# A change to a kernel

A Trainium2 kernel in Tile. Each change is traced through the code before it is run; then its result is given, and at the end why.

## The inputs

From the reference program:

~~~python
D_MODEL = 1024
BATCH = 1
SEQ = 1024
DEPTH = 1
N_META = 16
SSM_WIDTH = D_MODEL // 2
SSM_GROUP = 16
SSM_GROUPS = SSM_WIDTH // SSM_GROUP
SSM_STATE = 64
MLSTM_WIDTH = D_MODEL // 2
MLSTM_HEADS = 4
MLSTM_HEAD_DIM = MLSTM_WIDTH // MLSTM_HEADS
MLSTM_CHUNK = 64
QK_CONV = 4
FFN_DIM = 2816
FFN_CONV = 3
NORM_EPS = 1e-6
PAD_LOG_INPUT_GATE = -1e4
IN_WIDTHS = (SSM_WIDTH, MLSTM_WIDTH, MLSTM_WIDTH, MLSTM_WIDTH, MLSTM_WIDTH, MLSTM_HEADS, MLSTM_HEADS, D_MODEL, D_MODEL)
IN_SPLITS = tuple(int(s) for s in np.cumsum(IN_WIDTHS)[:-1])
N_IN = int(sum(IN_WIDTHS))
HEAD_DIM = 64
D_MIX = D_MODEL
RWKV_WIDTH = D_MIX // 2
ATTN_WIDTH = D_MIX - RWKV_WIDTH
RWKV_HEADS = RWKV_WIDTH // HEAD_DIM
ATTN_HEADS = ATTN_WIDTH // HEAD_DIM
W_LORA = max(32, int(round(1.8 * RWKV_WIDTH ** 0.5 / 32)) * 32)
A_LORA = max(32, int(round(1.8 * RWKV_WIDTH ** 0.5 / 32)) * 32)
G_LORA = max(32, int(round(0.6 * RWKV_WIDTH ** 0.8 / 32)) * 32)
ATTN_COLS = 3 * ATTN_WIDTH
def setup_inputs(seed=0):
    out = dict(first_inputs(seed))
    for name, value in second_inputs(seed + 1).items():
        if name != "x":
            out[name + "_2"] = value
    return out
def setup_inputs(seed=0):
    import zlib
    import numpy as np
    out = dict(_drawn_inputs(seed))
    spreads = {}
    factors = {}
    for name, (base, spread) in spreads.items():
        noise = np.random.default_rng([zlib.crc32(name.encode()), seed]).standard_normal(out[name].shape)
        drawn = base * np.exp(spread * noise) if base else spread * noise
        out[name] = jnp.asarray(drawn.astype(out[name].dtype))
    for name, factor in factors.items():
        out[name] = (out[name] * factor).astype(out[name].dtype)
    return out
~~~

## The kernel

This version passes the check below. Parts that the changes do not touch are left out, as marked.

~~~python
import math
from contextlib import ExitStack, contextmanager
import concourse.bass as bass
import concourse.tile as tile
from concourse import mybir
from concourse._compat import with_exitstack
F32 = mybir.dt.float32
F32R = mybir.dt.float32r
I32 = mybir.dt.int32
AF = mybir.ActivationFunctionType
ALU = mybir.AluOpType
AX = mybir.AxisListType
PSUM = bass.MemoryType.PSUM
DRAM = bass.MemoryType.DRAM
P = 128
D = 1024
KD = 8
NM = 16
T1 = 1040
T2 = 1024
# ... lines 21 to 29 left out
NT = 256
NC = NT // 32
SLOT = 1056
NMM = 3
# ... lines 34 to 43 stand in the diff
        self.const = ctx.enter_context(tc.tile_pool(name="const", bufs=1))
        self.glob = ctx.enter_context(tc.tile_pool(name="glob", bufs=1))
        self.tags = {"XHa": (self.glob, 4), "XHb": (self.glob, 4), "XLa": (self.glob, 4), "XLb": (self.glob, 4), "R": (self.glob, 1), "T": (self.glob, 3)}
        self.wp = ctx.enter_context(tc.tile_pool(name="wp", bufs=2))
        for t in ("wraw", "whi", "wlo"):
            self.tags[t] = (self.wp, 2)
        self.dr = ctx.enter_context(tc.tile_pool(name="dr", bufs=1, space=DRAM))
        self.n, self.sm, self.nsq = 0, None, 2
        self.turn = {"XH": 1, "XL": 1}
    def nm(self, s):
        self.n += 1
        return f"{s}_{self.n}"
    @contextmanager
    def region(self, name, **tags):
        pool = lambda n, b: self.tc.tile_pool(name=n, bufs=b, reuse_waits="tile")
        with pool(name, 1) as p, pool(name + "s", 2) as q, pool(name + "c", 1) as c:
            old = dict(self.tags), self.sm, self.const
            self.sm, self.const = q, c
# ... lines 62 to 67 stand in the diff
    def bank(self, shape, use):
        tag = self.use.get(use, use)
        return self.pp.tile(shape, F32, tag=tag, name=self.nm("p" + use), bufs=NMM if tag == "m" else 1)
    def slot(self, shape, dtype=F32, name="s", tag="S"):
        if tag in self.turn:
            self.turn[tag] ^= 1
            tag += "ab"[self.turn[tag]]
        pool, n = self.tags[tag]
        return pool.tile(shape, dtype, tag=tag, name=self.nm(name), bufs=n)
    def pack(self, sizes, name="pk", tag="S"):
        t = self.slot([P, SLOT], name=name, tag=tag)
        res, o = [], 0
        for n in sizes:
            res.append(t[:, o:o + n])
# ... lines 82 to 84 left out
    def cst(self, shape, dtype=F32, name="c"):
        n = self.nm(name)
        return self.const.tile(shape, dtype, tag=n, name=n)
    def small(self, shape, dtype=F32, tag="t", bufs=None):
        return self.sm.tile(shape, dtype, tag=tag, name=self.nm(tag), bufs=bufs)
    def mm_ps(self, shape):
        return self.bank(shape, "m")
    def q_ps(self, shape):
        if "q" in self.use:
            return self.bank(shape, "q")
        self.nq += 1
        return self.bank(shape, f"x{self.nq % (8 - NMM)}")
    def dram(self, shape, name="d"):
        n = self.nm(name)
        return self.dr.tile(shape, F32, tag=n, name=n)
    def dump(self, name, ap, view=None):
        if name in self.dbg:
            o = self.dbg[name]
            self.nc.sync.dma_start(out=view(o) if view else o, in_=ap)
    def dma(self, out, in_):
        self.nc.sync.dma_start(out=out, in_=in_)
    def tt(self, o, a, b, op, eng=None):
        (eng or self.nc.vector).tensor_tensor(out=o, in0=a, in1=b, op=op)
    def ts(self, o, a, s1, op0, s2=None, op1=None, eng=None):
        kw = {} if op1 is None else {"op1": op1}
        (eng or self.nc.vector).tensor_scalar(out=o, in0=a, scalar1=s1, scalar2=s2, op0=op0, **kw)
    def stt(self, o, a, s, b, op0, op1):
        self.nc.vector.scalar_tensor_tensor(out=o, in0=a, scalar=s, in1=b, op0=op0, op1=op1)
    def act(self, o, a, f, **kw):
        self.nc.scalar.activation(o, a, f, **kw)
    def split(self, src, shape, name="hl", hi_eng="act", tag=("XH", "XL")):
# ... lines 116 to 119 left out
    def split_to(self, hi, lo, src, hi_eng="act"):
        if hi_eng == "act":
            self.nc.scalar.copy(hi, src)
        else:
            self.ts(hi, src, 1.0, ALU.mult, eng=self.nc.gpsimd)
        self.tt(lo, src, hi.bitcast(F32), ALU.subtract)
    def weights(self, segs, gain=None):
        kt = max(k + s.shape[0] // P for s, k, _ in segs)
        m = max(c + s.shape[1] for s, _, c in segs)
        raw = self.wp.tile([P, kt, m], F32, tag="wraw", name=self.nm("wraw"))
# ... lines 130 to 137 left out
    def wcol(self, src, c0, m, gain=None):
# ... lines 139 to 141 left out
        nc.tensor.matmul(ps, a[0], b[0], start=start, stop=False, **kw)
        nc.tensor.matmul(ps, a[0], b[1], start=False, stop=False, **kw)
        nc.tensor.matmul(ps, a[1], b[0], start=False, stop=stop, **kw)
# ... lines 145 to 171 left out
    def more_constants(self):
        nc = self.nc
        self.mpos = self.cst([P, P], name="mpos")
        nc.gpsimd.memset(self.mpos, 0.0)
        nc.gpsimd.affine_select(out=self.mpos, in_=self.mpos, compare_op=ALU.is_ge, fill=-NEG, base=0,
                                pattern=[[1, P]], channel_multiplier=-1)
        self.identr = self.cst([P, P], F32R, name="identr")
        nc.vector.tensor_copy(self.identr, self.ident)
        wq, bq = self.par["w_qk_conv"].rearrange("p (t k) -> p t k", t=4), self.par["b_qk_conv"]
        self.wqk = self.cst([P, 32], name="wqk")
        self.bqk = self.cst([P, 8], name="bqk")
        w = self.wqk.rearrange("p (t k) -> p t k", t=4)
        for k0, s in ((0, 0.5), (4, 0.5 * 128.0 ** -0.5)):
            self.ts(w[:, :, k0:k0 + 4], wq[:, :, k0:k0 + 4], s, ALU.mult)
            self.ts(self.bqk[:, k0:k0 + 4], bq[:, k0:k0 + 4], s, ALU.mult)
    def params(self, specs):
# ... lines 188 to 193 left out
            st = self.wp.tile([P, P], F32, tag="wraw", name=self.nm("pst"))
# ... lines 195 to 209 left out
        for name, src, n in specs:
            if rows + n > P:
                flush()
            group.append((name, src, n))
# ... lines 214 to 221 left out
    def add_sums(self, ps, src, start, stop):
        n, bw = self.blocks(src.shape[1])
        for i in range(n):
            self.nc.tensor.matmul(ps[:bw, i:i + 1], src[:, i * bw:i * bw + bw], self.ones[:, 0:1],
# ... lines 226 to 228 left out
    def rstd(self, ps, w, n, out=None):
        nc = self.nc
        nb, bw = self.blocks(w)
        m, r, t = (self.small([P, 4], tag=f"rst{i}", bufs=2)[:bw, :nb] for i in range(3))
        self.ts(m, ps[:bw, :nb], 1.0 / n, ALU.mult, EPS, ALU.add)
        self.rsqrt_small(r, m, t)
        d = self.slot([P, 4, P], name="rdg", tag="T")[:bw, :nb, :bw]
        self.tt(d, self.ident[:bw, :bw].unsqueeze(1).to_broadcast([bw, nb, bw]), r.unsqueeze(2).to_broadcast([bw, nb, bw]),
                ALU.mult)
        res = self.q_ps([P, w])
        for i in range(nb):
            nc.tensor.matmul(res[:, i * bw:i * bw + bw], self.ones[:bw, :], d[:, i], start=True, stop=True)
        if out is not None:
            nc.scalar.copy(out, res)
        return res
    def square_acc(self, acc, src, j, a, b, scale=1.0):
        if j == 0:
            self.act(acc[:, a:b], src, AF.Square, scale=scale)
        else:
            sq = self.small([P, 512], tag="sq", bufs=self.nsq)[:, :b - a]
# ... lines 249 to 255 stand in the diff
        ps = self.sums_ps()
        self.add_sums(ps, acc[:, a:b], True, True)
        self.rstd(ps, b - a, n, out[:, a:b])
    def load_x(self):
        nc = self.nc
        self.xh = [self.slot([P, T1], F32R, "xh", "XH") for _ in range(KD)]
        self.xl = [self.slot([P, T1], F32R, "xl", "XL") for _ in range(KD)]
        acc = self.slot([P, T1], name="acc")
        nat = []
        for i, (a, b) in enumerate(TOK):
            t = self.slot([P, D], name="xn", tag="Y" if i < 8 else "U")
            src = self.I["meta_tokens"] if i == 0 else self.I["x"][0, a - NM:b - NM, :]
            self.dma(out=t[:b - a, :], in_=src)
            nat.append(t)
        for g in range(3):
            toks = TOK[3 * g:3 * g + 3]
            g0, g1 = toks[0][0], toks[-1][1]
            for k in range(KD):
                ps = self.q_ps([P, g1 - g0])
                for i, (a, b) in enumerate(toks):
# ... lines 276 to 279 left out
                self.tt(l, ps, h.bitcast(F32), ALU.subtract)
                if k == 0:
                    self.act(acc[:, g0:g1], ps, AF.Square)
                else:
                    sq = self.small([P, 512], tag="sq", bufs=self.nsq)[:, :g1 - g0]
                    self.act(sq, ps, AF.Square)
                    self.tt(acc[:, g0:g1], acc[:, g0:g1], sq, ALU.add, eng=nc.gpsimd)
        self.rs = self.slot([P, T1], name="rs", tag="R")
        for a, b in ((0, 416), (416, 832), (832, 1040)):
            self.rstd_chunk(self.rs, acc, a, b, D)
    def spill_x(self):
        self.dx = self.dram([KD, P, T1], "dx")
# ... lines 292 to 295 left out
    def exp_small(self, out, x, shape, tag="S"):
# ... lines 297 to 322 left out
        self.tt(a, ib, rhi.unsqueeze(2).to_broadcast(sh), ALU.mult, eng=g)
        self.tt(b, ib, rlo.unsqueeze(2).to_broadcast(sh), ALU.mult, eng=g)
        self.tt(t, a, b, ALU.add, eng=g)
# ... lines 326 to 329 left out
        self.tt(a, a, b, ALU.add, eng=g)
        self.ts(a, a, 3.1415925, ALU.min, -3.1415925, ALU.max, eng=g)
        self.act(sin, a, AF.Sin, scale=sgn[:, 0:1])
        self.stt(a, a, -1.0, a, ALU.mult, ALU.max)
        self.act(cos, a, AF.Sin, scale=-1.0, bias=self.hpi[:, 0:1])
    def ssm_params(self):
        nc, I, g = self.nc, self.I, self.nc.gpsimd
# ... lines 337 to 345 left out
        ps = self.q_ps([P, 2, G])
# ... lines 347 to 352 left out
        self.dma(out=dt, in_=I["ssm_log_dt"].to_broadcast([P, G]))
# ... lines 354 to 359 left out
        mg, ar, ars = (v9(t) for t in pk[0])
        ais, ain, _ = (v9(t) for t in pk[1])
# ... lines 362 to 401 left out
        b1, b2 = (g16(t) for t in self.pack([512, 512], "b12"))
# ... lines 403 to 408 left out
        self.tt(self.bb, b1, zrb, ALU.mult, eng=g)
        self.tt(bt, b2, zib, ALU.mult, eng=g)
        self.tt(self.bb, self.bb, bt, ALU.add, eng=g)
        self.tt(self.bb2, b2, zrb, ALU.mult, eng=g)
        self.tt(bt, b1, zib, ALU.mult, eng=g)
        self.tt(self.bb2, self.bb2, bt, ALU.subtract, eng=g)
# ... lines 415 to 491 left out
        self.dma(out=du, in_=us)
# ... lines 493 to 511 left out
        self.tt(sw, sw, sin, ALU.mult, eng=g)
        self.tt(z, z, sw, ALU.add, eng=g)
# ... lines 514 to 519 left out
        self.tt(sw, sw, sin, ALU.mult, eng=g)
# ... lines 521 to 531 left out
        self.dma(out=dy, in_=sw)
# ... lines 533 to 549 left out
        self.dma(out=dst[:, F0:], in_=t[:, F0:])
# ... lines 551 to 562 left out
        for _ in range(3):
# ... lines 564 to 570 left out
        ps = self.q_ps([P, 9, 2])
# ... lines 572 to 578 left out
        self.gt = self.small([P, 9, 8], tag="gt", bufs=1)
# ... lines 580 to 610 left out
        self.dma(out=bg, in_=self.I["b_gates"].to_broadcast([P, 8]))
# ... lines 612 to 629 left out
        ps = self.q_ps([P, 2, n])
# ... lines 631 to 664 left out
        self.dma(out=dm.rearrange("n h t -> (n h) t"), in_=mr)
# ... lines 666 to 671 left out
        self.act(floor, floor, AF.Exp, scale=-1.0)
# ... lines 673 to 689 left out
        self.act(th, c, AF.Tanh, scale=0.5 / s)
        self.stt(c, th, 1.0, c, ALU.add, ALU.mult)
        self.dma(out=dst, in_=c)
    def mlstm_head(self, h):
        nc, g = self.nc, self.g
        qT, kT = (self.slot([P, T1], name="qk", tag="U") for _ in range(2))
        self.dma(out=qT, in_=self.dq[0, h])
        self.dma(out=kT, in_=self.dq[1, h])
        mb = self.slot([P, T1], name="mb", tag="T")
        self.dma(out=mb[:, :16], in_=g["dm"][0:1, h, 0:16].to_broadcast([P, 16]))
        self.dma(out=mb[:, 16:].rearrange("p (n t) -> p n t", t=P),
                 in_=g["dm"][1:, h, :].unsqueeze(0).to_broadcast([P, 8, P]))
# ... lines 702 to 709 left out
        self.tt(qs, qs, qT, ALU.mult, eng=nc.gpsimd)
# ... lines 711 to 732 left out
        for i, (a, b) in enumerate(TOK):
# ... lines 734 to 739 left out
            sq = self.small([P, 512], tag="sq", bufs=self.nsq)
# ... lines 741 to 750 left out
        for q, (x0, x1) in enumerate(((0, 5), (5, 9))):
# ... lines 752 to 763 left out
        self.dma(out=to[:, F0:], in_=self.dq[2, h][:, F0:])
# ... lines 765 to 779 left out
    def ssm_glu(self, ya):
        yhl = [self.split(t, [P, T1], "yg") for t in ya]
        res = []
        for j in range(4):
            w = self.wcol(self.I["w_ssm_glu"][0], j * P, P)
            t = self.slot([P, T1], name="gl", tag="T")
            self.proj(w, yhl, CHF, lambda ci, a, b, ps: self.act(t[:, a:b], ps, AF.Tanh, scale=0.5))
            self.stt(t[:, F0:], t[:, F0:], 1.0, ya[j][:, F0:], ALU.add, ALU.mult)
            self.dump("ya2", t[:, F0:], lambda o: o[j][:, F0:])
            h, l = (self.slot([P, T1], F32R, "ya", t) for t in ("XH", "XL"))
            self.split_to(h[:, F0:], l[:, F0:], t[:, F0:])
            res.append((h, l))
        return res
    def merge_a(self, ya):
        res = []
        for j in range(KD):
            w = self.wcol(self.I["w_branch_ssm"][0], j * P, P)
            t = self.slot([P, T1], name="ma", tag="Y")
            self.dma(out=t[:, F0:], in_=self.dg[j][:, F0:])
            self.proj(w, ya, CHF, lambda ci, a, b, ps: self.stt(t[:, a:b], t[:, a:b], 1.0, ps, ALU.add, ALU.mult))
            res.append(t)
        return res
    def merge_b(self, ma, yb):
        res = []
        for j in range(KD):
            w = self.wcol(self.I["w_branch_mlstm"][0], j * P, P)
            t = self.slot([P, T1], name="mb", tag="U")
            self.dma(out=t[:, F0:], in_=self.dg[8 + j][:, F0:])
            h, l = self.slot([P, T1], F32R, "mh", "XH" if j < 4 else "XL"), self.slot([P, T1], F32R, "ml", "S")
            def sink(ci, a, b, ps):
                self.stt(t[:, a:b], t[:, a:b], 1.0, ps, ALU.add, ALU.mult)
                s = ma[j][:, a:b]
                self.tt(s, s, t[:, a:b], ALU.add, eng=self.nc.gpsimd)
                self.split_to(h[:, a:b], l[:, a:b], s)
            self.proj(w, yb, CHF, sink)
# ... lines 815 to 826 stand in the diff
                self.square_acc(acc, ps, j, a, b, 0.25)
# ... lines 828 to 833 stand in the diff
            for j in (KD - 2, KD - 1):
                def sink(ci, a, b, ps):
                    nc.scalar.copy(y[j][:, a:b], ps)
# ... lines 837 to 867 stand in the diff
        for r, i in ((r1, 0), (r2, 1)):
            self.dma(out=r, in_=src[:, c0:c0 + 2 * P].rearrange("(k i p) m -> i p k m", i=2, p=P)[i])
        a11, a21, a12, a22 = r1[:, :, :P], r1[:, :, P:], r2[:, :, :P], r2[:, :, P:]
# ... lines 871 to 873 left out
        for i, (s, a) in enumerate((("a11", a11), ("a12", a12))):
            w[s] = hi[:, 4 * i:4 * i + 4], lo[:, 4 * i:4 * i + 4]
            self.split_to(*w[s], a)
        def piece(a):
            h, l = self.slot([P, 4, P], F32R, "sh", "SH"), self.slot([P, 4, P], F32R, "sl", "SL")
            self.split_to(h, l, a)
            return h, l
        s1, s2 = (self.slot([P, 4, P], name="ss", tag="SS") for _ in range(2))
        self.tt(s1, a21, a22, ALU.add, eng=pool)
        self.tt(s2, s1, a11, ALU.subtract, eng=pool)
        w["s2"] = piece(s2)
        w["s1"] = piece(s1)
        self.tt(a21, a11, a21, ALU.subtract, eng=pool)
        w["s3"] = piece(a21)
# ... lines 888 to 894 stand in the diff
                acc[bank] = [self.bank([P, b - a], ("m", "x0", "m", "x1", "m", "x2", "x3", "x4")[self.bump() % 8]) for a, b in ch]
            for ps, (a, b) in zip(acc[bank], ch):
                for k in range(4):
                    h, l = fx.op[xn][k]
                    self.mm3(ps, (w[wn][0][:, k], w[wn][1][:, k]), (h[:, a:b], l[:, a:b]), start and k == 0, stop and k == 3, skip_group_check=True)
        def out(bank, i, half, add):
            for ps, (a, b) in zip(acc[bank], ch):
                d = dst[i][:, half * n + a:half * n + b]
# ... lines 903 to 906 left out
        prod("a", "a11", "x11", True, False)
        out("a", 0, 0, False)
        prod("b", "a12", "x21", True)
        out("b", 0, 0, True)
        prod("a", "s2", "t2", False, False)
        out("a", 0, 1, False)
        prod("c", "s1", "t1", True, False)
        out("c", 1, 1, False)
        prod("a", "s3", "t3", False, False)
        out("a", 1, 1, True)
        prod("c", "s4", "x22")
        out("c", 0, 1, True)
        prod("a", "a22", "t4")
# ... lines 920 to 923 left out
    def hidden(self, fx, w_gate, w_up, cw, cb, func):
        nc, n = self.nc, fx.n
        self.nb = 0
        res = self.dram([NF, P, T2], "dhid")
        off = 2 * n - T2
# ... lines 929 to 936 stand in the diff
                if z:
                    self.ts(g[:, :z], g[:, z:2 * z], 0.0, ALU.mult)
                self.ts(c[i], g[:, 2:], wc(2), ALU.mult, cb[:, f + i:f + i + 1], ALU.add)
# ... lines 940 to 947 stand in the diff
        return res
    def down(self, hid, w_down, y, last, each=None, after=None, between=None):
        nc = self.nc
        def load(f):
            g = self.slot([P, T2], name="hid", tag="T")
            self.dma(out=g, in_=hid[f])
            gh, gl, wh, wl = (self.slot(s, F32R, "dn", t) for s in ([P, T2], [P, KD, P]) for t in ("XH", "XL"))
            nc.scalar.copy(gh, g)
            self.tt(gl, g, gh.bitcast(F32), ALU.subtract, eng=nc.gpsimd)
            raw = self.wp.tile([P, KD, P], F32, tag="wraw", name=self.nm("wd")) if f % 2 else self.slot([P, KD, P], name="wd", tag="RW")
            self.dma(out=raw, in_=w_down[f * P:f * P + P, :].rearrange("f (k m) -> f k m", m=P))
            self.split_to(wh, wl, raw)
            return (gh, gl), (wh, wl)
        for f in range(0, NF, 2):
            fs = [load(f), load(f + 1)]
            end = f == NF - 2
            for a, b in last if end else CH2:
                for j in range(KD):
                    ps = self.mm_ps([P, b - a])
                    for i, (g, w) in enumerate(fs):
# ... lines 968 to 975 left out
                    after(a, b)
            if between:
# ... lines 978 to 988 stand in the diff
            if a == 0 and j < KD - 1:
                self.square_acc(acc, y[j][:, a:b], j, a, b)
                return
            if a not in tot:
                tot[a] = self.sums_ps()
                if a == 0:
                    self.add_sums(tot[a], acc[:, a:b], True, False)
            self.square_sum(tot[a], y[j][:, a:b], a > 0 and j == 0, j == KD - 1)
        self.down(hid, I["w_ffn_down"][0], y, CH2, each)
        rp = [self.rstd(tot[a], b - a, D) for a, b in CH2]
        self.rs = self.slot([P, T2], name="rs", tag="R")
        self.xh, self.xl = [], []
        for i, (a, b) in enumerate(CH2):
            tot = self.sums_ps()
            for j in range(KD):
                if j % 2 == 0:
                    x1 = self.slot([P, 2, b - a], name="x1", tag="XE")
                    self.dma(out=x1, in_=self.dx1[j:j + 2, :, a:b].rearrange("j p t -> p j t"))
                if i == 0:
                    self.xh.append(self.slot([P, T2], F32R, "xh", "XH"))
                    self.xl.append(self.slot([P, T2], F32R, "xl", "XL"))
                h, l = self.xh[j][:, a:b], self.xl[j][:, a:b]
                t = y[j][:, a:b]
                self.stt(t, t, gp[:, j:j + 1], rp[i], ALU.mult, ALU.mult)
                self.tt(t, t, x1[:, j % 2], ALU.add, eng=nc.gpsimd)
                nc.scalar.copy(h, t)
                self.tt(l, t, h.bitcast(F32), ALU.subtract, eng=nc.gpsimd if j % 2 else None)
                self.square_sum(tot, t, j == 0, j == KD - 1)
                self.dma(out=self.dx2[j, :, a:b], in_=t)
            self.rstd(tot, b - a, D, self.rs[:, a:b])
        for j in range(KD):
            self.dump("x2", y[j], lambda o: o[j])
        self.x = list(zip(self.xh, self.xl))
    def scales(self):
        par = self.par
        hw = self.cst([P, 16], name="hw")
        self.ts(hw[:, :4], par["w0"], 0.5, ALU.mult)
        self.ts(hw[:, 4:8], par["a0"], 0.5, ALU.mult)
# ... lines 1027 to 1032 stand in the diff
        nc, g = self.nc, self.nc.gpsimd
        self.blk = self.cst([P, P], name="blk")
        g.memset(self.blk, 0.0)
        for h in (0, 64):
            g.memset(self.blk[h:h + 64, h:h + 64], 1.0)
        self.mk = self.cst([P, 2, 32], name="mk")
        for r in range(0, P, 32):
            nc.vector.tensor_copy(self.mk[r:r + 32, 1, :], self.triu[:32, :32])
            self.tt(self.mk[r:r + 32, 0, :], self.triu[:32, :32], self.ident[:32, :32], ALU.subtract)
            if r % 64:
                self.ts(self.mk[r:r + 32, 0, :], self.mk[r:r + 32, 0, :], 0.5, ALU.mult)
    def lora_weights(self):
        self.reset = self.small([P, NT], tag="reset", bufs=1)
# ... lines 1046 to 1048 left out
        for i, nme in enumerate(("w_lora_up_2", "a_lora_up_2")):
            raw = self.slot([96, 512], name="lr", tag="V")
# ... lines 1051 to 1053 left out
            self.tt(lw[64:96, i], raw[64:96], lw[64:96, i].bitcast(F32), ALU.subtract)
        self.lw = lw
    def out_gate(self):
        nc = self.nc
        self.dbon = self.dram([4, P, 2, T2], "dbon")
        raw = self.slot([96, 512], name="lr", tag="V")
        self.dma(out=raw, in_=self.I["g_lora_up_2"][0])
        lg = self.slot([96, 2, 512], F32R, "lg", "Y")
        self.split_to(lg[:, 0], lg[:, 1], raw)
        for a, b in CH2:
            raw = self.slot([96, 512], name="gr", tag="V")
            self.dma(out=raw, in_=self.dlora[64:, a:b])
            self.ts(raw, raw, 1.0, ALU.add)
            gd = self.slot([96, 2, 512], F32R, "gd", "Y")
# ... lines 1068 to 1089 left out
        self.dma(out=self.dlora[:P], in_=l1)
        l2 = self.shifted(1664, 32, self.mixl[:, 0:1])
        self.act(l2, l2, AF.Tanh, scale=0.5)
        self.dma(out=self.dlora[P:], in_=l2)
# ... lines 1094 to 1096 left out
        self.dma(out=raw, in_=self.dlora[:64, NT * part:NT * part + NT])
# ... lines 1098 to 1124 left out
    def rwkv_unit(self, g, part, sl):
        nc, v, pool, par = self.nc, self.nc.vector, self.nc.gpsimd, self.par
        u = 2 * part + g
        t0 = NT * part
        ch = lambda t: t.rearrange("p q (c t) -> p q c t", t=32)
        V, tw, cs, sq, rn = (self.slot([P, 2, NT], name="pr", tag="V") for _ in range(5))
# ... lines 1131 to 1136 left out
        src = self.drkv[:, 2 * g:2 * g + 2, :, t0:t0 + NT]
        for q, kk, R, col in pairs:
            self.dma(out=K[:, q], in_=src[1, q].rearrange("p (c t) -> p c t", t=32))
        for q, kk, R, col in pairs:
            self.dma(out=R, in_=src[0, q].rearrange("p (c t) -> p c t", t=32))
        self.dma(out=V, in_=src[2].rearrange("q p t -> p q t"))
        for q, kk, R, col in pairs:
# ... lines 1144 to 1153 left out
        W, WI = ch(tw), ch(cs)
        self.act(tw, cs, AF.Exp, scale=rate)
        self.act(cs, cs, AF.Exp, scale=-rate)
        for e in range(2):
            v.tensor_copy(wd[:, :, :, e], W[64 * e:64 * e + 64, :, :, 31])
        for q, kk, R, col in pairs:
            self.ts(kk, K[:, q], col("k_k"), ALU.mult)
            self.act(ch(sq)[:, q], kk, AF.Square)
        ps = self.q_ps([P, 2, NT])
        nc.tensor.matmul(ps, self.blk, sq, start=True, stop=True)
        self.ts(rn, ps, 1e-24, ALU.max)
        self.act(sq, rn, AF.Ln)
        self.act(sq, sq, AF.Exp, scale=-0.5)
        self.stt(rn, rn, -0.5, sq, ALU.mult, ALU.mult)
        self.tt(rn, rn, sq, ALU.mult, eng=pool)
        self.stt(rn, rn, 1.5, sq, ALU.add, ALU.mult)
        for q, kk, R, col in pairs:
            self.tt(kk, kk, ch(rn)[:, q], ALU.mult)
        x = ch(rn)
        for q, kk, R, col in pairs:
# ... lines 1174 to 1176 left out
        for q, kk, R, col in pairs:
            self.stt(x[:, q], R, col("r_k"), K[:, q], ALU.mult, ALU.mult)
        ps = self.q_ps([P, 2, NT])
        nc.tensor.matmul(ps, self.blk, rn, start=True, stop=True)
        self.tt(sq, ps, V, ALU.mult)
        self.dma(out=self.dbon[2 * g:2 * g + 2, :, 0, t0:t0 + NT].rearrange("q p t -> p q t"), in_=sq)
        LT = [self.slot([P, NC, 2, 32], name="LT", tag="XLb" if u % 3 == 2 else "Y") for _ in range(4)]
        flat = lambda t: t.rearrange("p c i t -> p c (i t)")
        for q, kk, R, col in pairs:
# ... lines 1186 to 1232 left out
    def rwkv_chain(self, g, part, unit):
# ... lines 1234 to 1236 left out
        for c in range(NC):
# ... lines 1238 to 1247 left out
            S = self.rwkv_state(g, cg)
# ... lines 1249 to 1295 left out
    def rwkv_out(self, g, part):
        nc, par, pool = self.nc, self.par, self.nc.gpsimd
# ... lines 1298 to 1301 left out
        self.dma(out=yn, in_=self.dyn[t0:t0 + NT, 2 * g:2 * g + 2, :].rearrange("(t p) q v -> p t q v", p=P))
# ... lines 1303 to 1307 left out
        sq = self.slot([P, n, 64], name="sq", tag="V")
# ... lines 1309 to 1312 left out
        self.tt(y, y, r.unsqueeze(2).to_broadcast([P, n, 64]), ALU.mult, eng=pool)
# ... lines 1314 to 1369 left out
        self.tt(b, b, self.sin.to_broadcast([P, 8, P]), ALU.mult, eng=self.nc.gpsimd)
# ... lines 1371 to 1445 left out
        self.dma(out=self.dmx[h].rearrange("r i t -> i r t"), in_=mh.bitcast(F32))
        self.dma(out=qm[64:66].bitcast(F32), in_=self.dmx[h].rearrange("r i t -> r (i t)"))
    def attn_values(self, j):
        vT = self.slot([P, T2], name="vT", tag="wraw")
        self.dma(out=vT, in_=self.dqkv[2, j])
# ... lines 1451 to 1456 left out
    def attn_sum(self, j, e, hd):
# ... lines 1458 to 1463 left out
        on, st = self.on
        for ch in range(2):
# ... lines 1466 to 1492 left out
        sq = self.slot([P, 8, 2, 64], name="sqa", tag="R")
        self.act(sq, on, AF.Square)
        nc.vector.tensor_reduce(out=ss, in_=sq, axis=AX.X, op=ALU.add)
        f, t = (self.small([P, 8, 2], tag=n, bufs=2) for n in ("af", "at"))
# ... lines 1497 to 1501 left out
        self.tt(on, on, f.unsqueeze(3).to_broadcast([P, 8, 2, 64]), ALU.mult, eng=pool)
        y = self.slot([P, T2], name="yat", tag="R")
        g = self.par["attn_norm_gain"][:, j:j + 1]
        for ch in range(2):
            pb = self.bank([P, 4, P], "a")
            for i in range(4):
                nc.tensor.transpose(pb[:, i], on[:, 4 * ch + i].rearrange("p e v -> p (e v)"), self.ident)
            self.act(y[:, 512 * ch:512 * ch + 512], pb.rearrange("p i t -> p (i t)"), AF.Copy, scale=g)
        self.dump("yattn", y, lambda o: o[j])
        self.dma(out=self.dy[4 + j], in_=y)
    def attn(self):
# ... lines 1513 to 1515 left out
        for i in range(len(heads) + 1):
            cur, nxt = nxt, self.attn_max(*heads[i], hd) if i < len(heads) else None
            if i == 0:
                for _ in nxt:
# ... lines 1520 to 1524 left out
            for _ in cur:
                for _ in range(2 if n % 2 else 1):
                    if mx:
                        next(mx, None)
                n += 1
            if mx:
# ... lines 1531 to 1538 stand in the diff
            self.dma(out=raw, in_=self.dy[j])
            ys.append(self.split(raw, [P, T2], "ys", tag=("V", "XH" if j < 4 else "XL")))
        acc = self.slot([P, T2], name="acc", tag="R")
        self.dx3 = self.dram([KD, P, T2], "dx3")
        x = []
        for j in range(KD):
            x.append(self.slot([P, T2], name="xr", tag="Y"))
            self.dma(out=x[j], in_=self.dx2[j])
        w = lambda j: self.wcol(self.I["w_out_2"][0], j * P, P)
        def sink(j, tot):
            def f(ci, a, b, ps):
                t = x[j][:, a:b]
                self.tt(t, t, ps, ALU.add)
                self.dma(out=self.dx3[j, :, a:b], in_=t)
                if tot is None:
                    self.square_acc(acc, t, j, a, b)
                else:
                    self.square_sum(tot, t, False, j == KD - 1)
# ... lines 1557 to 1580 stand in the diff
                for j in (f - 2, f - 1):
                    x3 = self.slot([P, T2], name="x3", tag="XE")
                    self.dma(out=x3, in_=self.dx3[j])
                    self.tt(y[j], y[j], x3, ALU.add, eng=nc.gpsimd)
        def after(a, b):
            for i in range(a // P, b // P):
                o = self.slot([P, D], name="o", tag="XE")
                ss, m, r, t = (self.small([P, 2], tag=f"fn{i}", bufs=2) for i in range(4))
                pss = []
                for h in range(2):
                    ps = self.q_ps([P, 4, P])
                    for k in range(4):
                        nc.tensor.transpose(ps[:, k, :], y[4 * h + k][:, i * P:i * P + P], self.ident)
                    pss.append(ps.rearrange("p k d -> p (k d)"))
                    self.act(o[:, 512 * h:512 * h + 512], pss[h], AF.Square, accum_out=ss[:, h:h + 1])
                m, r, t = m[:, :1], r[:, :1], t[:, :1]
                self.tt(m, ss[:, :1], ss[:, 1:], ALU.add)
                self.ts(m, m, 1.0 / D, ALU.mult, EPS, ALU.add)
                self.rsqrt_small(r, m, t)
                for h in range(2):
                    c = slice(512 * h, 512 * h + 512)
                    self.stt(o[:, c], pss[h], r[:, 0:1], g[:, c], ALU.mult, ALU.mult)
                self.dma(out=self.out[0, i * P:i * P + P, :], in_=o)
# ... lines 1604 to 1646 stand in the diff
    du = [B.ssm_in(j) for j in range(4)]
    B.spill_x()
    dy = [B.ssm_batch(j, du[j]) for j in range(4)]
    B.merge_gates()
    B.qko()
    B.values()
    B.gate_math()
# ... lines 1654 to 1660 stand in the diff
    B.dy = B.dram([KD, P, T2], "dy2")
    with B.region("b2m", Y=8, K=2, L=3, V=8, U=1):
        B.use = {t: f"x{i}" for i, t in enumerate(("q", "a", "w", "c0", "c1"))}
        B.constants2()
        B.lora_weights()
        B.lora_in()
        B.out_gate()
        B.rkv(0)
        B.rotary_tables()
        B.attn_mask()
        B.attn_tiles()
        B.rwkv()
        B.attn_in()
        B.attn()
# ... lines 1675 to 1688 stand in the diff
        B.psum(ctx)
        B.par = B.params([
            ("g_mix_pre", I["g_mix_pre"][0].rearrange("(k p) -> k p", p=P), 8),
            ("g_mix_post", I["g_mix_post"][0].rearrange("(k p) -> k p", p=P), 8),
            ("w_qk_conv", I["w_qk_conv"][0].rearrange("t (k p) -> (t k) p", p=P), 32),
            ("b_qk_conv", I["b_qk_conv"][0].rearrange("(k p) -> k p", p=P), 8),
            ("g_head_norm", I["g_head_norm"][0].rearrange("(k p) -> k p", p=P), 4),
            ("g_ffn_pre", I["g_ffn_pre"][0].rearrange("(k p) -> k p", p=P), 8),
            ("g_ffn_post", I["g_ffn_post"][0].rearrange("(k p) -> k p", p=P), 8),
            ("b_ffn_conv", I["b_ffn_conv"][0].rearrange("(k p) -> k p", p=P), 22),
            ("w_ffn_conv", I["w_ffn_conv"][0].rearrange("t (k p) -> (t k) p", p=P), 66),
            ("mix_norm_gain", I["mix_norm_gain_2"][0].rearrange("(k p) -> k p", p=P), 8),
            ("mix", I["rwkv_shift_mix_2"][0, :1536].rearrange("(k p) -> k p", p=P), 12),
            ("mix_lora", I["rwkv_shift_mix_2"][0, 1536:1664].rearrange("(k p) -> k p", p=P), 1),
            ("w0", I["w0_2"][0].rearrange("(k p) -> k p", p=P), 4),
            ("a0", I["a0_2"][0].rearrange("(k p) -> k p", p=P), 4),
            ("k_k", I["k_k_2"][0].rearrange("(k p) -> k p", p=P), 4),
            ("k_a", I["k_a_2"][0].rearrange("(k p) -> k p", p=P), 4),
            ("r_k", I["r_k_2"][0].rearrange("(k h) p -> k (h p)", h=2), 4),
            ("ln_x_w", I["ln_x_w_2"][0].rearrange("(k p) -> k p", p=P), 4),
            ("attn_norm_gain", I["attn_norm_gain_2"][0].rearrange("(k p) -> k p", p=P), 4),
            ("ln_x_b", I["ln_x_b_2"][0].rearrange("(k p) -> k p", p=P), 4),
            ("ffn_norm_gain", I["ffn_norm_gain_2"][0].rearrange("(k p) -> k p", p=P), 8),
            ("ffn_conv_b", I["ffn_conv_b_2"][0].rearrange("(k p) -> k p", p=P), 22),
# ... lines 1713 to 1727 stand in the diff
    import concourse.bacc as _bacc
    import concourse.tile as _tile
    from concourse import mybir as _mybir
# ... lines 1731 to 1733 left out
    for name, value in inputs.items():
        a = _np.ascontiguousarray(value)
        arrays[f"in_{name}_dram"] = a
        args[name] = nc.dram_tensor(f"in_{name}_dram", a.shape, _mybir.dt.from_np(a.dtype), kind="ExternalInput").ap()
    shape, dtype = _OUTS[0]
    out = nc.dram_tensor("out_0_dram", shape, _mybir.dt.from_np(_np.dtype(dtype)), kind="ExternalOutput").ap()
    with _tile.TileContext(nc, schedule_with_timeline_sim=True) as tc:
        emit(tc, args, out)
    r = _run(nc, [arrays], core_ids=[0])
    return r.results[0]["out_0_dram"]
~~~

## The check

Each version is built for the chip and then run in the instruction-level simulator with its race detector on. The run must end, and the outputs must be finite and agree with the reference within bounds. A version can fail by a data race, a semaphore race, a deadlock, NaN or inf, wrong values, a read of memory that it has not written, or a refusal by the build. The simulator fills memory that was never written with NaN and refuses most reads of bytes that still belong to an earlier tile. Tile gives a tile its slot at its first write; tiles of one tag take their slots in the order in which the code first writes them, while other ready work may be reordered; a deadlock over slots is found when the kernel is built.

## Change 1, to the kernel above

~~~diff
--- before.py
+++ after.py
@@ -34,10 +34,10 @@
 CH1 = [(0, 352), (352, 696), (696, 1040)]
 F0 = 12
 HF = 514
-CHF = [(12, 354), (354, 696), (696, 1040)]
+CHF = [(12, 268), (268, 526), (526, 782), (782, 1040)]
 CH2 = [(0, 512), (512, 1024)]
 TOK = [(0, 16)] + [(16 + 128 * i, 144 + 128 * i) for i in range(8)]
-FFN_TAGS = dict(XE=3, W=3, RW=2, SH=6, SL=6, SS=2)
+FFN_TAGS = dict(XE=3, WC=1, WU=2, RW=2, SH=6, SL=6, SS=2)
 class Build:
     def __init__(self, ctx, tc, I, out, dbg=None):
         self.tc, self.nc, self.I, self.out, self.dbg = tc, tc.nc, I, out, dbg or {}
@@ -62,6 +62,15 @@
             self.tags.update({t: (p, n) for t, n in tags.items()})
             yield
             self.tags, self.sm, self.const = old
+    @contextmanager
+    def then(self, outer, first, tags, second):
+        with self.region(outer, Y=8), ExitStack() as a, ExitStack() as b:
+            a.enter_context(self.region(first, **tags))
+            def leave():
+                a.close()
+                self.nsq = 1
+                b.enter_context(self.region(second, **FFN_TAGS))
+            yield leave
     def psum(self, ctx):
         self.pp = ctx.enter_context(self.tc.tile_pool(name="ps", bufs=1, space=PSUM))
         self.use, self.nq = {}, 0
@@ -249,7 +258,8 @@
             self.act(sq, src, AF.Square, scale=scale)
             self.tt(acc[:, a:b], acc[:, a:b], sq, ALU.add, eng=self.nc.gpsimd)
     def square_sum(self, ps, src, start, stop, scale=1.0):
-        sq = self.small([P, 512], tag="sq", bufs=self.nsq)[:, :src.shape[1]]
+        n = src.shape[1]
+        sq = self.small([P, 264], tag="sqs", bufs=3)[:, :n] if n <= 264 else self.small([P, 512], tag="sq", bufs=self.nsq)[:, :n]
         self.act(sq, src, AF.Square, scale=scale)
         self.add_sums(ps, sq, start, stop)
     def rstd_chunk(self, out, acc, a, b, n):
@@ -815,12 +825,10 @@
             self.dump("merged4", ma[j][:, F0:], lambda o: o[j][:, F0:])
             res.append((h, l))
         return res
-    def mix_out(self, mg):
+    def mix_out(self, mg, leave):
         nc = self.nc
         y = [self.slot([P, T1], name="y", tag="Y") for _ in range(KD)]
         acc = self.slot([P, T1], name="acc")
-        gq = self.cst([P, KD], name="gq")
-        self.ts(gq, self.par["g_mix_post"], 0.25, ALU.mult)
         for j in range(KD - 2):
             def sink(ci, a, b, ps):
                 nc.scalar.copy(y[j][:, a:b], ps)
@@ -828,6 +836,7 @@
             self.proj(self.wcol(self.I["w_out"][0], j * P, P), mg, CHF, sink)
         w = [self.wcol(self.I["w_out"][0], j * P, P) for j in (KD - 2, KD - 1)]
         self.dx1 = self.dram([KD, P, T2], "dx1")
+        fx = Halves(self, [t[:, F0:] for t in y], HF, self.par["g_ffn_pre"])
         def products(a, b):
             tot = self.sums_ps()
             self.add_sums(tot, acc[:, a:b], True, False)
@@ -837,31 +846,31 @@
                     self.square_sum(tot, ps, False, j == KD - 1, 0.25)
                 self.proj(w[j - KD + 2], mg, [(a, b)], sink)
             return self.rstd(tot, b - a, D)
-        def update(a, b, rp):
+        def update(a, b, rp, tag):
             tot = self.sums_ps()
-            for j0 in range(0, KD, 3):
-                n = min(3, KD - j0)
-                xr = self.slot([P, 3, 352], name="xr", tag="U")[:, :, :b - a]
-                self.dma(out=xr[:, :n], in_=self.dx[j0:j0 + n, :, a:b].rearrange("j p t -> p j t"))
-                for j in range(j0, j0 + n):
+            for j0 in (0, 4):
+                xr = self.slot([P, 4, 258], name="xr", tag=tag)[:, :, :b - a]
+                self.dma(out=xr, in_=self.dx[j0:j0 + 4, :, a:b].rearrange("j p t -> p j t"))
+                for j in range(j0, j0 + 4):
                     t = y[j][:, a:b]
-                    self.stt(t, t, gq[:, j:j + 1], rp, ALU.mult, ALU.mult)
-                    self.tt(t, t, xr[:, j - j0], ALU.add, eng=nc.gpsimd)
+                    self.stt(t, t, self.gq[:, j:j + 1], rp, ALU.mult, ALU.mult)
+                    self.tt(t, t, xr[:, j - j0], ALU.add, eng=None if j % 3 == 2 else nc.gpsimd)
                     self.square_sum(tot, t, j == 0, j == KD - 1)
                     a1 = max(a, NM)
                     self.dma(out=self.dx1[j, :, a1 - NM:b - NM], in_=y[j][:, a1:b])
-            return tot
-        fx = Halves(self, [t[:, F0:] for t in y], HF, self.par["g_ffn_pre"])
-        rp = [products(a, b) for a, b in CHF[:2]]
-        for i, (a, b) in enumerate(CHF):
-            tot = update(a, b, rp[i])
-            if i == 0:
-                rp.append(products(*CHF[2]))
             fx.scale(a - F0, b - F0, self.rstd(tot, b - a, D))
-            if i == 1:
-                fx.first()
+        rp = [products(*CHF[i]) for i in (0, 1)]
+        for i in (0, 1):
+            update(*CHF[i], rp[i], "U")
+            fx.early(CHF[i][0] - F0, CHF[i][1] - F0)
+            rp.append(products(*CHF[i + 2]))
+        leave()
+        for i in (2, 3):
+            update(*CHF[i], rp[i], "WU")
+            fx.front(CHF[i][0] - F0 - HF, CHF[i][1] - F0 - HF)
+        fx.back()
         return fx
-    def unit(self, fx, src, c0, dst):
+    def unit(self, fx, src, c0, dst, fine=False):
         nc, n, pool = self.nc, fx.n, self.nc.gpsimd
         r1 = self.wp.tile([P, 4, 2 * P], F32, tag="wraw", name=self.nm("wra"))
         r2 = self.slot([P, 4, 2 * P], name="wrb", tag="RW")
@@ -888,7 +897,7 @@
         self.tt(a12, a12, s2, ALU.subtract, eng=pool)
         w["s4"] = piece(a12)
         w["a22"] = piece(a22)
-        ch = [(0, n)] if n <= 512 else [(0, 256), (256, n)]
+        ch = [(0, 256), (256, n)] if fine or n > 512 else [(0, n)]
         acc = {}
         def prod(bank, wn, xn, start=False, stop=True):
             if start:
@@ -929,8 +938,8 @@
         z = max(0, 2 - off)
         for f in range(0, NF, 2):
             gt = [self.slot([P, z + 2 * n], name="gt", tag="T") for _ in range(2)]
-            self.unit(fx, w_gate, f * P, [g[:, z:] for g in gt])
-            c = [self.slot([P, T2], name="cv", tag="TW"[i]) for i in range(2)]
+            self.unit(fx, w_gate, f * P, [g[:, z:] for g in gt], f == 0)
+            c = [self.slot([P, T2], name="cv", tag=("T", "WC")[i]) for i in range(2)]
             for i in range(2):
                 wc = lambda t: cw[:, NF * t + f + i:NF * t + f + i + 1]
                 g = gt[i][:, z + off - 2:]
@@ -940,8 +949,8 @@
                 self.stt(c[i], g[:, 1:1 + T2], wc(1), c[i], ALU.mult, ALU.add)
                 self.stt(c[i], g[:, :T2], wc(0), c[i], ALU.mult, ALU.add)
                 self.act(c[i], c[i], func)
-            u = [self.slot([P, 2 * n], name="up", tag="W") for _ in range(2)]
-            self.unit(fx, w_up, f * P, u)
+            u = [self.slot([P, 2 * n], name="up", tag="WU") for _ in range(2)]
+            self.unit(fx, w_up, f * P, u, f == 0)
             for i in range(2):
                 self.tt(u[i][:, off:], u[i][:, off:], c[i], ALU.mult, eng=nc.gpsimd)
                 self.dma(out=res[f + i], in_=u[i][:, off:])
@@ -978,11 +987,10 @@
                 between(f)
     def ffn1(self, fx):
         nc, I, par = self.nc, self.I, self.par
-        fx.second()
         hid = self.hidden(fx, I["w_ffn_gate"][0], I["w_ffn_up"][0], par["w_ffn_conv"], par["b_ffn_conv"], AF.Gelu_apprx_tanh)
         gp = par["g_ffn_post"]
         y = [self.slot([P, T2], name="y", tag="Y") for _ in range(KD)]
-        acc = self.slot([P, T2], name="acc", tag="W")
+        acc = self.slot([P, T2], name="acc", tag="WC")
         self.dx2 = self.dram([KD, P, T2], "dx2")
         tot = {}
         def each(j, a, b):
@@ -1027,6 +1035,8 @@
         self.ts(hw[:, 8:12], par["k_a"], 0.5, ALU.mult)
         self.ts(hw[:, 12:], par["k_a"], -0.5, ALU.mult, 1.0, ALU.add)
         self.w0h, self.a0h, self.ka1, self.ka0 = (hw[:, i:i + 4] for i in (0, 4, 8, 12))
+        self.gq = self.cst([P, KD], name="gq")
+        self.ts(self.gq, par["g_mix_post"], 0.25, ALU.mult)
         self.mixl = self.cst([32, 1], name="mixl")
         self.dma(out=self.mixl, in_=self.I["rwkv_shift_mix_2"][:, 1664:1696].rearrange("o p -> p o"))
     def constants2(self):
@@ -1531,8 +1541,8 @@
                 for _ in mx:
                     pass
                 nxt = self.attn_sum(*heads[i], hd)
-    def mix_out2(self):
-        nc = self.nc
+    def mix_out2(self, leave):
+        nc, n = self.nc, T2 // 2
         ys = []
         for j in range(KD):
             raw = self.slot([P, T2], name="yr", tag="YR")
@@ -1557,24 +1567,32 @@
             return f
         for j in range(KD - 2):
             self.proj(w(j), ys, CH2, sink(j, None))
-        fx = Halves(self, x, T2 // 2, self.par["ffn_norm_gain"])
+        fx = Halves(self, x, n, self.par["ffn_norm_gain"])
         wl = [w(j) for j in (KD - 2, KD - 1)]
-        for a, b in CH2:
+        def products(a, b):
             tot = self.sums_ps()
             self.add_sums(tot, acc[:, a:b], True, False)
             for j in (KD - 2, KD - 1):
                 self.proj(wl[j - KD + 2], ys, [(a, b)], sink(j, tot))
-            fx.scale(a, b, self.rstd(tot, b - a, D))
-            if a == 0:
-                fx.first()
+            return self.rstd(tot, b - a, D)
+        ch = [(a, a + 256) for a in range(0, T2, 256)]
+        rs = [products(*ch[i]) for i in (0, 1)]
+        for i in (0, 1):
+            fx.scale(*ch[i], rs[i])
+            fx.early(*ch[i])
+            rs.append(products(*ch[i + 2]))
+        leave()
+        for i in (2, 3):
+            fx.scale(*ch[i], rs[i])
+            fx.front(ch[i][0] - n, ch[i][1] - n)
+        fx.back()
         return fx
     def ffn2(self, fx):
         nc, I, par = self.nc, self.I, self.par
-        fx.second()
         w = I["w_ffn_up_2"][0]
         hid = self.hidden(fx, w[:, :FF], w[:, FF:], par["ffn_conv_w"], par["ffn_conv_b"], AF.Silu)
         y = [self.slot([P, T2], name="y", tag="Y") for _ in range(KD)]
-        g = self.slot([P, D], name="g", tag="W")
+        g = self.slot([P, D], name="g", tag="WC")
         self.dma(out=g, in_=I["final_norm_gain_2"].unsqueeze(0).to_broadcast([P, D]))
         def between(f):
             if f in (2, 4, 6, 8):
@@ -1604,43 +1622,45 @@
         self.down(hid, I["w_ffn_down_2"][0], y, [(a, a + 256) for a in range(0, T2, 256)], None, after, between)
 class Halves:
     def __init__(self, B, x, n, gain):
-        self.B, self.x, self.n, self.gain, self.op = B, x, n, gain, {}
+        self.B, self.x, self.n, self.gain, self.op, self.tmp = B, x, n, gain, {}, None
     def scale(self, a, b, rs):
         for k in range(KD):
             t = self.x[k][:, a:b]
             self.B.stt(t, t, self.gain[:, k:k + 1], rs, ALU.mult, ALU.mult)
-    def add(self, name, tag, src):
-        t = self.B.slot([P, 2, self.n], F32R, name, tag)
-        self.B.split_to(t[:, 0], t[:, 1], src)
-        self.op.setdefault(name, []).append((t[:, 0], t[:, 1]))
-    def first(self):
+    def put(self, name, k, tag, src, a, b):
+        op = self.op.setdefault(name, [])
+        if k == len(op):
+            t = self.B.slot([P, 2, self.n], F32R, name, tag)
+            op.append((t[:, 0], t[:, 1]))
+        self.B.split_to(op[k][0][:, a:b], op[k][1][:, a:b], src)
+    def early(self, a, b):
         for i, (name, tag) in enumerate((("x11", "XH"), ("x21", "XL"))):
             for k in range(4):
-                self.add(name, tag, self.x[2 * k + i][:, :self.n])
-    def second(self):
-        B, n, pool, x = self.B, self.n, self.B.nc.gpsimd, self.x
-        tmp = []
-        def front(k):
-            x11, x12, x21, x22 = (x[2 * k + i][:, h * n:h * n + n] for i in range(2) for h in range(2))
-            tmp.append(B.slot([P, 2, n], name="t12", tag="T"))
-            t1, t2 = tmp[k][:, 0], tmp[k][:, 1]
+                self.put(name, k, tag, self.x[2 * k + i][:, a:b], a, b)
+    def front(self, a, b):
+        B, n, pool = self.B, self.n, self.B.nc.gpsimd
+        if self.tmp is None:
+            self.tmp = B.slot([P, 2, 2, 258], name="t12", tag="WC")
+            u, v = (B.slot([P, 2, n], name="t34", tag="WU") for _ in range(2))
+            x = self.x
+            self.t3 = [x[0], x[2], x[4], v[:, 0]]
+            self.t4 = [x[1], x[3], u[:, 0], v[:, 1]]
+        for k in range(4):
+            x11, x12, x21, x22 = (self.x[2 * k + i][:, h * n + a:h * n + b] for i in range(2) for h in range(2))
+            t1, t2 = (self.tmp[:, k % 2, i, :b - a] for i in range(2))
             B.tt(t1, x12, x11, ALU.subtract)
             B.tt(t2, x22, t1, ALU.subtract)
-            self.add("t2", "XH", t2)
-            self.add("t1", "XL", t1)
-            B.tt(t1, x22, x12, ALU.subtract, eng=pool)
-            B.tt(t2, x21, t2, ALU.subtract, eng=pool)
-        def back(k):
-            self.add("x22", ("XE", "R", "Y", "Y")[k], x[2 * k + 1][:, n:2 * n])
-            self.add("t3", "Y" if k else "XE", tmp[k][:, 0])
-            self.add("t4", "Y" if k else "XE", tmp[k][:, 1])
+            self.put("t2", k, "XH", t2, a, b)
+            self.put("t1", k, "XL", t1, a, b)
+            B.tt(self.t3[k][:, a:b], x22, x12, ALU.subtract, eng=pool)
+            B.tt(self.t4[k][:, a:b], x21, t2, ALU.subtract, eng=pool)
+    def back(self):
+        n = self.n
         for k in range(4):
-            if k == 3:
-                back(0)
-            front(k)
-        for k in range(1, 4):
-            back(k)
-def block1(B, upto=99):
+            self.put("x22", k, ("XE", "R", "Y", "Y")[k], self.x[2 * k + 1][:, n:2 * n], 0, n)
+            self.put("t3", k, "Y" if k else "XE", self.t3[k][:, :n], 0, n)
+            self.put("t4", k, "Y" if k else "XE", self.t4[k][:, :n], 0, n)
+def block1(B, leave):
     B.load_x()
     B.x = list(zip(B.xh, B.xl))
     B.ssm_params()
@@ -1654,7 +1674,7 @@
     ya = B.ssm_glu([B.ssm_out(j, dy[j]) for j in range(4)])
     yb = [B.mlstm_head(h) for h in range(4)]
     mg = B.merge_b(B.merge_a(ya), yb)
-    return B.mix_out(mg)
+    return B.mix_out(mg, leave)
 def block2(B):
     B.rstate = {}
     B.nsq = 2
@@ -1675,14 +1695,10 @@
         for part in range(T2 // NT):
             for g in range(2):
                 B.rwkv_out(g, part)
-    B.nsq = 1
     B.use = {}
-    with B.region("y2", Y=8):
-        with B.region("m2", V=8, YR=6):
-            fx = B.mix_out2()
-        with B.region("f2", **FFN_TAGS):
-            B.ffn2(fx)
-def emit(tc, I, out, dbg=None, upto=99):
+    with B.then("y2", "m2", dict(V=8, YR=6), "f2") as leave:
+        B.ffn2(B.mix_out2(leave))
+def emit(tc, I, out, dbg=None):
     with ExitStack() as ctx:
         B = Build(ctx, tc, I, out, dbg)
         B.constants()
@@ -1713,15 +1729,10 @@
             ("ffn_conv_w", I["ffn_conv_w_2"][0].rearrange("t (k p) -> (t k) p", p=P), 66),
         ])
         B.scales()
-        with B.region("y1", Y=8):
-            with B.region("b1", S=10, U=2):
-                B.more_constants()
-                fx = block1(B, upto)
-            B.nsq = 1
-            with B.region("f1", **FFN_TAGS):
-                B.ffn1(fx)
-        if upto > 2:
-            block2(B)
+        with B.then("y1", "b1", dict(S=10, U=2), "f1") as leave:
+            B.more_constants()
+            B.ffn1(block1(B, leave))
+        block2(B)
 _OUTS = [((1, 1024, 1024), "float32")]
 def kernel(**inputs):
     import numpy as _np
~~~

### Trace

1. Hunks in the diff's order.
 - `CHF` becomes four chunks of 256, 258, 256 and 258 columns. In `FFN_TAGS`, `W=3` becomes `WC=1, WU=2`.
 - `then` opens the outer region and the first region. `leave` closes the first and opens the second in the middle of the trace.
 - `square_sum` uses a new small tag `sqs`, 3 buffers of 264 floats, for widths up to 264.
 - `mix_out` takes `leave`. `update` loads `xr` as `[P, 4, 258]` under a passed tag, `"U"` and later `"WU"`, and now also scales. The call order is new.
 - `unit` gains `fine`. `hidden` uses tags `WC` and `WU`. `ffn1` drops `fx.second()` and puts `acc` in `WC`.
 - `gq` moves into `scales`. `mix_out2` goes to 256-column chunks with `leave`. `ffn2` puts `g` in `WC`.
 - `Halves` is rewritten as `put`, `early`, `front` and `back`, with new tiles `t12` (`WC`) and `t34` (`WU`, two).
 - `block1` takes `leave`; `block2` and `emit` use `then`.

2. Chunk arithmetic. With `F0 = 12` and `HF = 514`, `CHF[0]` and `CHF[1]` map to 0..256 and 256..514 of the low half. `CHF[2]` minus 526 gives 0..256, and `CHF[3]` gives 256..514. The halves are covered exactly. 256 = 2·128 and 258 = 3·86, so a block count of at most 4 exists for both. `blocks` itself is left out.

3. `proj` is also left out. Does it hold one `m` bank per chunk at once? With four chunks and `NMM=3` that would matter, but the printed lines do not show it, so nothing is concluded.

4. PSUM for `rp`. `sums_ps` is left out. If it drew from `q_ps`, the earlier code would already give the second `update`'s `tot` the bank of `rp[1]` (call 9 against call 4, modulo 5) while `rp[1]` is still read, and that code passes. So it draws elsewhere. Counting only `rstd`: rp0=1, rp1=2, scale=3, rp2=4, scale=5, rp3=6 (bank 1, after rp0's last read), scale=7 (bank 2, rp1 is done), scale=8 (bank 3). Each old tenant is finished before the bank is taken again.

5. `leave` and lifetimes. `a.close()` ends `b1`, hence `acc`, the low parts of `mg` (tag `S`) and the `U` tiles. Their last readers are `products(*CHF[3])`, called at i=1, before `leave()`. Afterwards `y` is in the outer `Y`, `rp` in PSUM, `dx` in DRAM, and `gq` was made in `scales` under the top `const` pool. No name outlives its pool.

6. `early` before the last products. `mg` still holds four `XH` and four `XL` tiles, two in each of the a and b tags. `x11` and `x21` need two more in each, and each tag has 4 slots; `yb` has been consumed by `merge_b`. That is enough. The tile is 2·514 = 1028 floats, under `T1`'s 1040.

7. Tags of the second region, block 1, by hand. `WU` has 2 slots (`WU=2`, passed as `bufs=n`).
 - i=2: `update(*CHF[2], rp[2], "WU")` runs `for j0 in (0, 4)` and makes two `xr` tiles, filled by DMA. Both slots are taken. Their readers are the `tt` adds of this call, so both are released once it ends.
 - `fx.front(0, 256)`: `self.tmp is None`, so `u, v = (B.slot([P, 2, n], name="t34", tag="WU") for _ in range(2))`. `self.t4[2]` is `u[:, 0]`, first written at k=2 by the `pool` subtract. `self.t3[3]` and `self.t4[3]` are `v`, first written at k=3. Both tiles therefore have their slots by the end of this first `front`, and both `WU` slots are occupied.
 - i=3: `update(*CHF[3], rp[3], "WU")` makes `xr` under `WU` again. Its first write is `self.dma(out=xr, ...)`.

8. Can that third pair get a slot? It needs `u` or `v` released. The last accesses of `u` and `v` are `put("t4", 2, ...)`, `put("t3", 3, ...)` and `put("t4", 3, ...)` in `fx.back()`, which read `[:, :n]`, all 514 columns. Columns 256..514 of them are written by `front(256, 514)`, whose inputs `x12` and `x22` are columns of `y` that `update(3)` computes.

9. Does the add really depend on `xr`? `self.tt(t, t, xr[:, j - j0], ALU.add, ...)` reads `xr` into `y[j][:, a:b]`, then `fx.scale` multiplies the same columns, then `front(3)` reads them. So the cycle is: `xr` DMA waits for the release of `u` or `v`; that release waits for `back`; `back` waits for `front(3)`; `front(3)` waits for `update(3)`; `update(3)` waits for `xr`.

10. Could first-write order avoid it? Tiles of one tag are first written in code order, so `xr` of i=3 comes after `u` and `v`. Even the opposite order is excluded, as `u` and `v` are written inside `front(2)`, traced earlier. Nor can `XE` lend a slot, since the tag passed is literally `"WU"`. The cycle holds on every schedule.

11. Remaining places, briefly. In `back` the `Y` demand is 2+3+3 = 8. At k=1 `y[0]` and `y[1]` are free; at k=2 `y[2]`, `y[3]`, then `y[4]` or `y[5]` after `put("t3", 2)`; at k=3 the rest. That order closes. `R` is free, as the block's earlier `rs` is finished.

12. `mix_out2` has no `xr` in `WU`: `x` is already resident, so `t34` alone occupies the two slots, and `WU` is clear when `hidden` asks for `up`. `unit` with `fine` opens 6 banks in a rotation of 8, so a bank never recurs inside one unit. `sqs` adds 3168 bytes per partition to a region; no total can be formed from the printed lines.

13. Weighing. The `WU` shortage in block 1's second `update` after `leave` is certain, and it is met while slots are assigned, when the kernel is built. Step 3's unseen `proj` could only add another failure of the same class. The forecast is a deadlock over slots.

Verdict before the run: it deadlocks (chance of passing: 4 in 100).

### Result

The version deadlocked.

~~~text
DeadlockException: Deadlock detected!
Tile wra_1288_9937 (needed by I-9939, InstDMACopy from kernel.py::114) is waiting for a slot of tag 'wraw' of pool 'wp' (bufs=2); all of that tag's slots are held by wra_1238_9471, wra_1262_9701.
Tile wrb_1289_9938 (needed by I-9940, InstDMACopy from kernel.py::114) is waiting for a slot of tag 'RW' of pool 'f1' (bufs=2); all of that tag's slots are held by wrb_1239_9472, wrb_1263_9702.
Tile sh_1246_9489 (needed by I-9491, InstTensorCopy from kernel.py::131) is waiting for a slot of tag 'SH' of pool 'f1' (bufs=6); all of that tag's slots are held by sh_1218_9249, sh_1220_9253, sh_1222_9258, sh_1224_9263, sh_1226_9267, sh_1244_9485.
Tile px0_1257_9536 (needed by I-9549, InstMatmult from kernel.py::151) is waiting for a slot of tag 'x0' of pool 'ps' (bufs=1); all of that tag's slots are held by px0_1229_9272.
Tile ss_1267_9712 (needed by I-9714, InstTensorTensor from kernel.py::116) is waiting for a slot of tag 'SS' of pool 'f1' (bufs=2); all of that tag's slots are held by ss_1242_9481, ss_1266_9711.
Tile pm_1256_9535 (needed by I-9537, InstMatmult from kernel.py::151) is waiting for a slot of tag 'm' of pool 'ps' (bufs=3); all of that tag's slots are held by pm_1228_9271, pm_1230_9299, pm_1232_9353.
Tile px4_1281_9766 (needed by I-9779, InstMatmult from kernel.py::151) is waiting for a slot of tag 'x4' of pool 'ps' (bufs=1); all of that tag's slots are held by px4_1255_9508.
Tile xr_1182_9068 (needed by I-9069, InstDMACopy from kernel.py::114) is waiting for a slot of tag 'WU' of pool 'f1' (bufs=2); all of that tag's slots are held by t34_1171_9025, t34_1172_9026.
If the tiles on a line above must be live at the same time, raise bufs= for their tag or give some of them another tag.
  line 1751, in kernel: with _tile.TileContext(nc, schedule_with_timeline_sim=True) as tc:
~~~

## Trying a fix

Steps 7 to 10 found this fault: `xr_1182` waits for `WU`, `bufs=2`, held by `t34_1171` and `t34_1172`. The `xr` tiles need slots released before `back`; `XE` has 3, first used otherwise in `back`. No other printed tile repeats the slip.

~~~diff
--- before.py
+++ after.py
@@ -867,5 +867,5 @@
         leave()
         for i in (2, 3):
-            update(*CHF[i], rp[i], "WU")
+            update(*CHF[i], rp[i], "XE")
             fx.front(CHF[i][0] - F0 - HF, CHF[i][1] - F0 - HF)
         fx.back()
~~~

The four `xr` tiles rotate through three `XE` slots and are released by their own adds; `back` then puts `x22`, `t3` and `t4` of k=0 there, and `u`, `v` keep `WU`. `XE` grows from 1028 to 1032 floats, 4112 to 4128 bytes, the same once padded to 32. What could remain is a second fault that the deadlock hid, such as one in a left-out line. A pass is the likelier outcome. Chance of passing: 84 in 100.

The patched version passed the check.

The run confirms that `XE` can carry `xr`, that the change fits with `sqs`, and that no second fault was hidden; the patched version was not run on a chip. The patch cures the fault: the `xr` loads no longer wait for the slots of `u` and `v`. It gives up no part of the change and adds no order between `update` and `front`. No other printed place needs mending.

## Why change 1 failed

A slot is held until its tile's last use has finished, so a tile must not wait for a slot whose holder's last use depends on that same tile. The rule comes from the tags' `bufs` and the build's message.

Before the change, `xr` lay in tag `U` of region `b1`, while `t12` lay in `T` and was made in `second()`, after all the updates. Neither could wait for the other's slot.

On a chip. The build stops while the instructions are being ordered, so no program exists and nothing reaches a chip.

The trace in hindsight. The forecast was right, by the real cause, and steps 7 to 9 decided it. Step 5 is false in one part: "Their last readers are `products(*CHF[3])`" does not hold for the `U` tiles, whose last readers are the adds in `update(*CHF[1], rp[1], "U")`. Step 4 inferred the unseen `sums_ps` from the passing code, and that inference does not follow: a `tot` in the bank of `rp[1]` could have waited for the last `stt` that reads `rp[1]`, which does not depend on `tot`, so the earlier code could pass either way. Step 3 left `proj` open and step 12 the space for `sqs`; the patched version keeps the four chunks and `sqs` and passes, so both doubts are settled, and the `back` order of step 11 closes. No second fault appeared.

To carry over. When a tile written anew per trip shares a tag with tiles that live across the trips, count the slots at each trip after those tiles are first written, and check whether the holders' last use depends on the waiting tile.
